# Two-layer transformer with top-k attention, stick-breaking attention and product-key experts

A Trainium2 kernel in raw Bass, and a series of changes to it. Each change is traced through the code, then its result is given.

The kernel carries 272 tokens, 16 meta tokens and two tiles of 128, through layer 0, and the two tiles through layer 1, where the meta tokens only supply keys and values; each layer is an attention block followed by a product-key expert block. Layer 0 attends with a softmax over keys picked by a small indexer, and layer 1 uses a cumulative-sum form of attention. The expert block runs in groups of 16 tokens: ids are chosen on the vector engine, rows are gathered by indirect DMA into ring slots, and the weighted sum builds up in PSUM banks 6 and 7. While one tile's groups run, the `work` table places the next tile's attention and projection pieces into 16 numbered slots per step on each engine. Every engine has its own program, and only counting semaphores order the engines against each other on the shared SBUF tiles and the eight PSUM banks.

## The inputs

The reference program's inputs, by name, type and shape:

~~~text
x: float32 [1, 256, 1024]
meta_tokens: float32 [16, 1024]
a_norm: float32 [1, 1024]
a_w_in: float32 [1, 1024, 1860]
a_q_norm: float32 [1, 128]
a_k_norm: float32 [1, 128]
a_w_o: float32 [1, 1024, 1024]
kv_norm: float32 [1024]
kv_w: float32 [1024, 512]
b_norm: float32 [1, 1024]
b_w_q: float32 [1, 1024, 1024]
b_w_o: float32 [1, 1024, 1024]
ffn_norm: float32 [2, 1024]
peer_w_q: float32 [2, 1024, 2048]
peer_subkeys: float32 [2, 2, 128, 128]
peer_u: float32 [2, 16384, 1024]
peer_v: float32 [2, 16384, 1024]
~~~

## The kernel

This version passes the check below. Parts that the changes do not touch are left out, as marked.

~~~python
from contextlib import ExitStack
import concourse.bass as bass
from concourse import mybir
F32 = mybir.dt.float32
U32 = mybir.dt.uint32
ALU = mybir.AluOpType
ACT = mybir.ActivationFunctionType
AX = mybir.AxisListType
P = 128
D = 1024
KC = D // P
META = 16
TILES = 3
NT = [META, P, P]
OFF = [0, META, META + P]
T = META + 2 * P
KEYS = [META, META + P, T]
HEADS = 8
KV = 2
GROUP = HEADS // KV
IDX_HEADS = 4
TOPK = 64
Q_COLS = HEADS * 128
A_COLS = 1860
EXPERTS = 16384
NKEYS = 128
SEL = 16
GT = 16
SCALE = 128.0 ** -0.5
IDX_SCALE = 1.0 / 16.0
EPS = 1e-6
NEG = -1.0e30
MASKED = -3.0e38
TAKEN = -3.4e38
TAKEN_BELOW = -3.2e38
WB = 6
XC = META + P
UP_STEPS = 15
class Chain:
    def __init__(self, eng, sem):
        self.eng, self.sem, self.n, self.off = eng, sem, 0, 0
    def do(self, ins):
        self.n += 1
        ins.then_inc(self.sem, 1)
        self.eng.wait_ge(self.sem, self.n + self.off)
def build(nc, x, meta, a_norm, a_w_in, a_q_norm, a_k_norm, a_w_o, kv_norm, kv_w, b_norm, b_w_q, b_w_o,
# ... lines 47 to 49 left out
    with ExitStack() as ctx:
        def sb(name, cols, dt=F32, rows=P):
            return ctx.enter_context(nc.sbuf_tensor(name, [rows, cols], dt))
        def sem(name):
            return ctx.enter_context(nc.semaphore(name))
        bank = ctx.enter_context(nc.psum_tensor("banks", [P, 8, 512], F32))
# ... lines 56 to 68 left out
        QT = qt_t[:, :].rearrange("p (c g m) -> p c g m", c=2, m=P)
        QTw = qt_t[:, :].rearrange("p (c g h t) -> p c g h t", c=2, h=HEADS, t=GT)
        dg_t = sb("diagonals", 16 * P)
        DG = dg_t[:, :].rearrange("p (k m) -> p k m", m=P)
        l_t = sb("logits", GROUP * T)
        L = l_t[:, :].rearrange("p (h k) -> p h k", k=T)
# ... lines 75 to 77 left out
        SC, WK = e_t[:, 0:T], e_t[:, T:2 * T]
# ... lines 79 to 83 left out
        PT = pt_t[:, :].rearrange("p (j m) -> p j m", m=512)
        TMP = pt_t[:, 0:1280]
# ... lines 86 to 88 left out
        PJ = {(1, "all"): qt_t[:, 0:1920], (0, "k"): qt_t[:, 1920:3840], (0, "q"): o_t[1][:, 0:Q_COLS],
              (2, "k"): re_t[:, 256:2176], (2, "q"): re_t[:, 256:2176]}
        PJ = {k: a.rearrange("p (b d) -> p b d", d=P) for k, a in PJ.items()}
        XR = sb("x_rows", D)
        XH = sb("x_norm", D)
        grow = [sb(f"ffn_gain_row{l}", D) for l in range(2)]
        V_t = sb("values", TILES * 256)
        V = V_t[:, :].rearrange("p (i d) -> p i d", d=256)
# ... lines 97 to 102 left out
        WI = WI_t[:, :].rearrange("p (i h) -> p i h", i=TILES)
        BIAS = sb("bias", T)
        BIAS0 = sb("bias_T0", META)
        LATER = sb("later", T + 1)
        rope_t = sb("rope", TILES * 48)
        RO = rope_t[:, :].rearrange("p (i c) -> p i c", c=48)
# ... lines 109 to 120 left out
        SELW = sb("select_wide", 240)
        SG = sb("select_group", P)
        XS = sb("select_tokens", P)
        QG = sb("group_queries_T", 2 * P)
# ... lines 125 to 135 left out
        OH = sb("one_hot", 2 * 256)
        id_f = sb("id_f", 3 * SEL)
        IDU = [sb(f"ids_u{p}", SEL, U32) for p in range(2)]
        IDV = [sb(f"ids_v{p}", SEL, U32) for p in range(2)]
        nb0 = sb("minus_best", 1)
        GE = sb("gate_exp", SEL)
        GS = sb("gate_sum", 2)
        GA = [sb(f"gates{p}", SEL) for p in range(2)]
        DOT = sb("dots", SEL)
        GL = sb("gelu", SEL)
        AV = sb("activations", SEL)
        SSQ = sb("sum_squares", 11)
        MS = sb("mean_squares", 11)
        RT = sb("roots", 11)
        RS = sb("rstd", 11)
# ... lines 151 to 219 left out
        NORM = {("a", 1): 0, ("a", 0): 1, ("a", 2): 2, ("f0", 1): 3, ("f0", 0): 4, ("f0", 2): 5,
                ("b", 0): 6, ("b", 1): 7, ("f1", 1): 8, ("b", 2): 9, ("f1", 2): 10}
        XTC = [2, 4, 6, 8, 10, 12, 14, 18, 20, 24, 26]
        GAIN = {"a": 0, "kv": 1, "b": 2, "f0": 3, "f1": 4}
        PARTS = {(1, "all"): 1, (0, "k"): 2, (2, "k"): 3, (0, "q"): 4, (2, "q"): 5}
        WITH_Q = {(1, "all"): 1, (0, "q"): 2, (2, "q"): 3}
        WITH_K = {(1, "all"): 1, (0, "k"): 2, (2, "k"): 3}
        ATT = {(0, 1): 0, (0, 0): 1, (0, 2): 2, (1, 1): 3, (1, 2): 4}
        STEPS = {(0, 1): 0, (0, 2): 24, (1, 1): 48, (1, 2): 84}
        STREAM = ([("a_wo", m) for m in range(8)] + [("pq0", m) for m in range(16)]) * 2 + \
                 ([("kv", m) for m in range(4)] + [("b_wq", m) for m in range(8)] +
                  [("b_wo", m) for m in range(8)] + [("pq1", m) for m in range(16)]) * 2
        EV = [sum(k not in ("a_wo", "b_wo") for k, _ in STREAM[:b]) for b in range(len(STREAM) + 1)]
        WO_CHUNK = {(0, 1): 0, (0, 2): 2, (1, 1): 4, (1, 2): 6}
        PBANK = {(1, "all"): 0, (0, "k"): 6, (2, "k"): 6, (0, "q"): 4, (2, "q"): 6}
        KBANK = [4, 2, 6]
        def turn_bank(l, i, g, j):
            return 2 * g + j if (l, i) == (0, 1) else (0, 4, 5)[j]
        def pv_bank(l, i, g):
            return 4 + g if (l, i) == (0, 1) else 3
        def logit_banks(l, i, g):
            n, keys = NT[i], KEYS[i]
            if (l, i) == (0, 1):
                return bank[:n, 2 * g:2 * g + 2, :].rearrange("p b (t k) -> p (b t) k", k=256)[:, :, :keys]
            return bank[:n, 0:4, :keys]
        def logits_at(l, i, g):
            return R4 if (l, i, g) == (0, 1, 1) else L
        PTD = {(0, 1): 0, (0, 2): 2, (1, 1): 4, (1, 2): 6}
        LOOPED = (1, 2)
        FIN = {(0, 1): 1, (0, 0): 2, (0, 2): 3, (1, 1): 4, (1, 2): 5}
        HEAD_RANGE = {"all": (0, 10), "q": (0, 8), "k": (8, 10)}
        def first_block(l, i, kind):
            at = {"wo": 0, "pq": 8} if l == 0 else {"kv": 0, "bq": 4, "wo": 12, "pq": 20}
            return STEPS[l, i] + at[kind]
        def group_no(l, i, j):
            return {(0, 1): 0, (0, 0): 8, (0, 2): 9, (1, 1): 17, (1, 2): 25}[l, i] + j
        def group_at(i, j):
            return {1: 0, 0: 8, 2: 9}[i] + j
        ROUTE = 7
        def half_work(l, i, g, slots=(0, 0, 2, 4, 6, 7)):
            return [(k, name, l, i, g) for k, name in zip(slots, ("logits", "soft_a", "soft_b", "turn", "turned", "pv"))]
        def norm_work(k, kind, i):
            return [(k, "norm", kind, i), (k + 1, "xhT", kind, i), (k + 2, "xT", kind, i)]
        def blocks_work(name, what, blocks, slots):
            return [(k, name, *what, m) for m, k in zip(blocks, slots, strict=True)]
        def attention_b(i):
            wo = [("wo", (1, i)), ("pq", (1, i))]
            return {1: ((norm_work(0, "b", 0) if i == 1 else []) + norm_work(2, "b", i) +
                        blocks_work("kv", (i,), range(0, 4), (6, 9, 11, 13)) + blocks_work("bq", (i,), range(0, 1), (15,))),
                    2: blocks_work("bq", (i,), range(1, 8), (1, 3, 5, 7, 10, 12, 14)),
                    3: half_work(1, i, 0),
                    4: half_work(1, i, 1) + blocks_work(*wo[0], range(0, 4), (8, 10, 12, 14)) +
                       [(15, "res", 1, i, 0)],
                    5: (blocks_work(*wo[0], range(4, 8), (0, 2, 4, 6)) + [(7, "res", 1, i, 1)] +
                        norm_work(8, "f1", i) + blocks_work(*wo[1], range(0, 3), (11, 13, 15))),
                    6: blocks_work(*wo[1], range(3, 11), (0, 2, 4, 6, 9, 11, 13, 15)),
                    7: blocks_work(*wo[1], range(11, 16), (0, 1, 3, 5, 6))}
        wo_a, pq_a = ("wo", (0, 2)), ("pq", (0, 2))
        work = {(0, 1, 0): [(0, "project", 0, "q"), (ROUTE + 1, "project", 2, "q")],
                (0, 1, 1): [(1, "qk", 0, "q"), (2, "qkT", 0, "q"), (3, "qk_out", 0, "q"),
                            (4, "qk", 2, "q"), (6, "qkT", 2, "q"), (6, "qk_out", 2, "q")],
                (0, 1, 2): half_work(0, 0, 0, (0, 0, 0, 1, 1, 2)) + half_work(0, 0, 1, (3, 3, 3, 4, 4, 5)),
                (0, 1, 3): half_work(0, 2, 0),
                (0, 1, 4): half_work(0, 2, 1) + blocks_work(*wo_a, range(0, 4), (8, 10, 12, 14)),
                (0, 1, 5): ([(0, "res", 0, 2, 0)] + blocks_work(*wo_a, range(4, 8), (1, 3, 5, 6)) + [(7, "res", 0, 2, 1)] +
                            norm_work(8, "f0", 0) + norm_work(10, "f0", 2) + blocks_work(*pq_a, range(0, 2), (13, 15))),
                (0, 1, 6): blocks_work(*pq_a, range(2, 10), (0, 2, 4, 6, 9, 11, 13, 15)),
                (0, 1, 7): blocks_work(*pq_a, range(10, 16), (0, 1, 3, 4, 5, 6))}
        for l, i, nxt in ((0, 2, 1), (1, 1, 2)):
            for j, steps in attention_b(nxt).items():
                work[l, i, j] = steps
        IN_ROW_BANKS = ("qkT", "logits")
        ORDER = [(0, 1), (0, 0), (0, 2), (1, 1), (1, 2)]
        GROUPS = [(l, i, j) for l, i in ORDER for j in range(8 if i else 1)]
        RING = 8
        STRIDE = 1
        def before(l, i, j):
            if not number(j):
                return l, i, j - 1
            n = group_no(l, i, j)
            return GROUPS[n - 1] if n else None
        def after(l, i, j):
            if not number(j):
                return l, i, j + 1
            n = group_no(l, i, j)
            return GROUPS[n + 1] if n + 1 < len(GROUPS) else None
        def number(n):
            return isinstance(n, int)
        def ends(l, i, j):
            return number(j) and j == (7 if i else 0)
        def walk(eng, step, chain=None, per=0):
            for l, i in ORDER:
                if (l, i) != LOOPED:
# ... lines 313 to 326 left out
        def gaps(steps, l, i, j, slot):
            if number(j):
                for k, name, *what in work.get((l, i, j), ()):
                    if k == slot and name in steps:
                        steps[name](*what)
        block = ctx.enter_context(nc.Block())
        @block.sync
        def _(sp):
# ... lines 335 to 340 left out
            for c in range(KC):
# ... lines 342 to 345 left out
                if c == 1:
                    sp.dma_start(RO[:META, 0, :], rope[0:META, :]).then_inc(s_rope, 16)
                    sp.dma_start(RO[:, 1:3, :], rope[META:T, :].rearrange("(i p) c -> p i c", p=P)).then_inc(s_rope, 16)
                    sp.dma_start(qg[:, :], a_q_norm.broadcast_to([P, P])).then_inc(s_rope, 16)
                    sp.dma_start(kg[:, :], a_k_norm.broadcast_to([P, P])).then_inc(s_rope, 16)
            for l in range(2):
                sp.dma_start(grow[l][:, :], ffn_norm[l:l + 1].broadcast_to([P, D])).then_inc(s_grow, 16)
            rows = {"a_wo": a_w_o[0], "b_wo": b_w_o[0], "pq0": peer_w_q[0], "pq1": peer_w_q[1], "kv": kv_w,
                    "b_wq": b_w_q[0]}
# ... lines 355 to 387 left out
            def gather(table, ids, k, slot):
                pool.indirect_dma_start(
                    out=ring[:, slot, :], out_offset=None, in_=table,
                    in_offset=bass.IndirectOffsetOnAxis(ap=ids[:, k:k + 1], axis=0)).then_inc(s_ld[slot], 16)
            def carry(n):
                if not number(n):
                    pool.sem_inc(s_carry, 1)
# ... lines 395 to 414 left out
            def step(l, i, j, par):
                n = group_no(l, i, j)
                for k in range(16):
                    u_rows_of(n, par, k)
                    if not (number(n) and n == 0):
                        v_rows_of(n - 1, 1 - par, k)
# ... lines 421 to 424 left out
        def _(act):
            c = Chain(act, s_actc)
            A = act.activation
            def norm(kind, i):
                k, n = NORM[kind, i], NT[i]
                if k:
                    act.wait_ge(s_xhT, 2 * k)
                if kind == "a":
                    act.wait_ge(s_x[i], 16)
                elif kind == "b":
                    act.wait_ge(s_fin, FIN[0, i])
                elif i:
                    act.wait_ge(s_res, WO_CHUNK[0 if kind == "f0" else 1, i] + 2)
                A(XH[:n, :], hx[:n, i, :], ACT.Square, accum_out=SSQ[:n, k:k + 1]).then_inc(s_ssq, 1)
                act.wait_ge(s_ms, k + 1)
                A(RT[:n, k:k + 1], MS[:n, k:k + 1], ACT.Sqrt).then_inc(s_root, 1)
                act.wait_ge(s_rstd, k + 1)
                A(XH[:n, :], hx[:n, i, :], ACT.Copy, scale=RS[:n, k:k + 1]).then_inc(s_xh, 1)
            def project(i, part):
                n, b, pj = NT[i], PBANK[i, part], PJ[i, part]
                act.wait_ge(s_proj, PARTS[i, part])
                if part != "k":
                    ins = A(pj[:n, 0:8, :], bank[:n, b:b + 2, :].rearrange("p b (h d) -> p (b h) d", d=P), ACT.Copy)
                    b += 2
                if part != "q":
                    if i == 0:
                        ins = A(pj[:n, 14, 0:64], bank[:n, b + 1, 0:64], ACT.Copy)
                    else:
                        A(pj[:n, 12:15, :].rearrange("p b d -> p (b d)")[:, 0:320], bank[:n, b + 1, 0:320], ACT.Copy)
                        ins = A(WI[:n, i, :], bank[:n, b + 1, 320:324], ACT.Copy)
                ins.then_inc(s_pj, 1)
            def qk(i, part):
                n, h0, h1 = NT[i], *HEAD_RANGE[part]
                act.wait_ge(s_hms, PARTS[i, part])
                A(hs[:n, 20 + h0:20 + h1], hs[:n, h0:h1], ACT.Sqrt).then_inc(s_hroot, 1)
            def qk_out(i, part):
                n = NT[i]
                act.wait_ge(s_qkT, PARTS[i, part])
                src = bank[:, 0:2, :].rearrange("p b (h n) -> p (b h) n", n=n) if n == P else \
                    bank[:, 0, :8 * n].rearrange("p (h n) -> p h n", n=n)
                A(qT[i][:, :, :], src, ACT.Copy).then_inc(s_qk, 1)
            def select(i):
                n = NT[i]
                act.wait_ge(s_idx, i)
                A(R4[:n, :, :KEYS[i]], bank[:n, 0:4, :KEYS[i]], ACT.Relu, scale=IDX_SCALE).then_inc(s_relu, 1)
            def soft(l, i, g):
                n, keys, t = NT[i], KEYS[i], ATT[l, i]
                u = 2 * t + g
                act.wait_ge(s_e1, u + 1)
                if l == 0:
                    z = logits_at(l, i, g)[:n, :, :keys]
                    A(z, z, ACT.Exp).then_inc(s_e2, 1)
                else:
                    c.do(A(E4[:n, :, :keys], E4[:n, :, :keys], ACT.Exp, scale=-1.0))
                    A(E4[:n, :, :keys], E4[:n, :, :keys], ACT.Ln, bias=1.0).then_inc(s_e2, 1)
                    act.wait_ge(s_e3, u - 6 + 1)
                    A(L[:n, :, :keys], L[:n, :, :keys], ACT.Exp).then_inc(s_probb, 1)
            def turned(l, i, g):
                n, u = NT[i], 2 * ATT[l, i] + g
                act.wait_ge(s_PTp, u + 1)
                A(PT[:n, i, :GROUP * n], bank[:n, turn_bank(l, i, g, i), :GROUP * n], ACT.Copy).then_inc(s_PT, 1)
            def pv(l, i, g):
                n, u = NT[i], 2 * ATT[l, i] + g
                act.wait_ge(s_pv, u + 1)
                A(oT[i][:, GROUP * g:GROUP * (g + 1), :],
                  bank[:, pv_bank(l, i, g), :GROUP * n].rearrange("p (h n) -> p h n", n=n), ACT.Copy).then_inc(s_oT, 1)
            def copied(b, dst, src):
                act.wait_ge(s_wbu, b + 1)
                return A(dst, src, ACT.Copy)
            def pq(l, i, m):
                b = first_block(l, i, "pq") + m
                with_0 = l == 0 and i == 2
                g0, g1 = (8 if with_0 else group_at(i, 0)), group_at(i, 0) + 8
                w = GT * (g1 - g0)
                copied(b, QTw[:, m % 2, g0:g1, m // 2, :],
                       bank[:, 3 + EV[b] % 3, :w].rearrange("p (g t) -> p g t", t=GT)).then_inc(s_ev, 1)
# ... lines 501 to 508 left out
                    if i == 1:
                        copied(b, V[:META, 0, d], bank[:META, k, P:2 * P])
                    copied(b, V[:, i, d], bank[:, k, :P]).then_inc(s_ev, 1)
            def bq(i, m):
                b = first_block(1, i, "bq") + m
                copied(b, qT[i][:, m, :], bank[:, 3 + EV[b] % 3, :P]).then_inc(s_ev, 1)
            gap = {"norm": norm, "project": project, "qk": qk, "qk_out": qk_out, "soft_a": soft, "turned": turned,
                   "pv": pv, "pq": pq, "kv": kv, "bq": bq}
            act.wait_ge(s_const, 1)
            for i in (1, 0, 2):
                norm("a", i)
            project(1, "all")
            qk(1, "all")
            project(0, "k")
            qk_out(1, "all")
            qk(0, "k")
            select(1)
            for g in range(2):
                soft(0, 1, g)
            project(2, "k")
            for g in range(2):
                turned(0, 1, g)
                pv(0, 1, g)
            qk(2, "k")
            norm("f0", 1)
            select(2)
            for m in range(16):
                pq(0, 1, m)
            act.wait_ge(s_ev, 16)
            def route(l, i, j):
                n = group_no(l, i, j)
                first = number(n) and n == 0
                def carry():
                    if not number(n):
                        act.sem_inc(s_carry, 1)
                r = NORM[("f0", "f1")[l], i]
                nt = NT[i]
                g = group_at(i, j)
# ... lines 547 to 551 left out
                A(QG[:, :].rearrange("p (c m) -> p c m", c=2), QT[:, :, bass.ds(g, 1), :].rearrange("p c o m -> p c (o m)"),
                  ACT.Copy).then_inc(s_QG, 1)
                if not first:
                    act.wait_ge(s_xr, n)
                    carry()
                A(XS[:nt, :].rearrange("p (h t) -> p h t", t=GT),
                  ident[:nt, bass.ds(16 * j, 16)].unsqueeze(1).broadcast_to([nt, HEADS, GT]),
                  ACT.Copy, scale=RS[:nt, r:r + 1]).then_inc(s_XS, 1)
                if not first:
                    act.wait_ge(s_IDU, n)
                act.wait_ge(s_s, n + 1)
                A(S0[:, :], bank[:, 2, 0:2 * P], ACT.Copy).then_inc(s_S, 1)
                act.wait_ge(s_best, n + 1)
                A(GE[:, :], best[:, :], ACT.Exp, bias=nb0[:, :], accum_out=GS[:, 0:1]).then_inc(s_gexp, 1)
            def step(l, i, j, par):
                n = group_no(l, i, j)
                first = number(n) and n == 0
                def carry():
                    if not number(n):
                        act.sem_inc(s_carry, 1)
# ... lines 572 to 582 left out
                for k in range(16):
                    if not first and k % 4 == 0:
                        act.wait_ge(s_vused, 16 * (n - 1) + k + 4)
                    A(DG[:, k, :], SG[:, :], ACT.Copy, scale=AV[:, k:k + 1]).then_inc(s_DG, 1)
            route(*GROUPS[0])
            walk(act, step, c, 1)
        @block.vector
        def _(dve):
# ... lines 591 to 597 left out
            def inverse_root(dst, ms, root, tmp):
                c.do(dve.reciprocal(dst, root))
                c.do(tt(tmp, ms, dst, ALU.mult))
                c.do(tt(tmp, tmp, dst, ALU.mult))
                c.do(ts(tmp, tmp, -0.5, 1.5, ALU.mult, ALU.add))
                return tt(dst, dst, tmp, ALU.mult)
            def norm(kind, i):
                k, n = NORM[kind, i], NT[i]
                dve.wait_ge(s_ssq, k + 1)
                ts(MS[:n, k:k + 1], SSQ[:n, k:k + 1], 1.0 / D, EPS, ALU.mult, ALU.add).then_inc(s_ms, 1)
                dve.wait_ge(s_root, k + 1)
                inverse_root(RS[:n, k:k + 1], MS[:n, k:k + 1], RT[:n, k:k + 1], nt_[:n, 0:1]).then_inc(s_rstd, 1)
            def xt(kind, i):
                k, n = NORM[kind, i], NT[i]
                o = META if i else 0
                if kind == "a":
                    outs = [("a", xT if i == 1 else xT2)]
                elif kind == "b":
                    outs = [("kv", xT2)] + ([("b", xT)] if i else [])
                else:
                    outs = [(kind, xT)]
                for hf in range(2):
                    dve.wait_ge(s_xhT, 2 * k + hf + 1)
                    src = bank[:, 4 + hf, :4 * n].rearrange("p (c n) -> p c n", n=n)
                    for gain, dst in outs:
                        a = GAIN[gain] * 8 + 4 * hf
                        tt(dst[:, 4 * hf:4 * hf + 4, o:o + n], src,
                           gcol[:, a:a + 4].unsqueeze(2).broadcast_to([P, 4, n]), ALU.mult).then_inc(s_xT, 1)
            def rotate(view, i, hd, at, heads):
                n = NT[i]
# ... lines 628 to 637 left out
                return tt(b, t[2], t[3], ALU.add)
            def project(i, part):
                n, b = NT[i], PBANK[i, part] + (2 if part == "all" else 0)
                dve.wait_ge(s_proj, PARTS[i, part])
                dve.tensor_copy(PJ[i, part][:n, 8:10, :], bank[:n, b, 0:256].rearrange("p (b d) -> p b d", d=P))
                dve.tensor_copy(V[:n, i, :], bank[:n, b, 256:512]).then_inc(s_pjd, 1)
            def qk(i, part):
                n, p, pj = NT[i], PARTS[i, part], PJ[i, part]
                h0, h1 = HEAD_RANGE[part]
                heads = h1 - h0
                dve.wait_ge(s_pj, p)
                if part != "q":
                    dve.wait_ge(s_pjd, WITH_K[i, part])
                qk = pj[:n, h0:h1, :]
                ms, rs, rt, tmp = (hs[:n, 10 * m + h0:10 * m + h1] for m in range(4))
                if p > 1:
                    dve.wait_ge(s_roped, p - 1)
                if (i, part) == (2, "k"):
                    dve.wait_ge(s_pv, 2)
                sq = TMP[:n, :heads * P].rearrange("p (h d) -> p h d", d=P)
                c.do(tt(sq, qk, qk, ALU.mult))
                c.do(dve.reduce_sum(ms, sq, AX.X))
                ts(ms, ms, 1.0 / P, EPS, ALU.mult, ALU.add).then_inc(s_hms, 1)
                if part != "q":
                    index = pj[:n, 12:15, :].rearrange("p b (t d) -> p (b t) d", d=64)
                    a = 0 if i else 4
                    c.do(rotate(index[:, a:5, :], i, 8, 32, 5 - a))
                    dve.tensor_copy(pj[:n, 14, 64:128], pj[:n, 14, 0:64])
                dve.wait_ge(s_hroot, p)
                c.do(inverse_root(rs, ms, rt, tmp))
                c.do(tt(qk, qk, rs.unsqueeze(2).broadcast_to([n, heads, P]), ALU.mult))
                if part != "k":
                    ins = tt(pj[:n, 0:8, :], pj[:n, 0:8, :], qg[:n, :].unsqueeze(1).broadcast_to([n, 8, P]), ALU.mult)
                if part != "q":
                    ins = tt(pj[:n, 8:10, :], pj[:n, 8:10, :], kg[:n, :].unsqueeze(1).broadcast_to([n, 2, P]), ALU.mult)
                c.do(ins)
                rotate(qk, i, 16, 0, heads).then_inc(s_roped, 1)
            def k_out(i, part):
                n, b = NT[i], KBANK[i]
                dve.wait_ge(s_qkT, PARTS[i, part])
                if n == P:
                    dve.tensor_copy(kT[:, :, OFF[i]:OFF[i] + n], bank[:, b, 0:256].rearrange("p (h n) -> p h n", n=n))
                    dve.tensor_copy(qiT[i][:, :, :], bank[:, b, 256:512].rearrange("p (h n) -> p h n", n=n))
                    c.do(dve.tensor_copy(kiT[:, OFF[i]:OFF[i] + n], bank[:, b + 1, 0:n]))
                else:
                    src = bank[:, b, :3 * n].rearrange("p (h n) -> p h n", n=n)
                    dve.tensor_copy(kT[:, :, :n], src[:, 0:2, :])
                    c.do(dve.tensor_copy(kiT[:, :n], src[:, 2, :]))
                dve.sem_inc(s_qkd, 1)
            def later(i, strict):
                a = P + META - OFF[i] + strict
                return LATER[:NT[i], a:a + KEYS[i]]
            def select(i):
                n, keys = NT[i], KEYS[i]
                dve.wait_ge(s_relu, i)
                c.do(ts(SC[:n, :keys], R4[:n, 0, :keys], WI[:n, i, 0:1], None, ALU.mult))
                for h in range(1, IDX_HEADS):
                    c.do(stt(SC[:n, :keys], R4[:n, h, :keys], WI[:n, i, h:h + 1], SC[:n, :keys], ALU.mult, ALU.add))
                c.do(tt(SC[:n, :keys], SC[:n, :keys], later(i, 0), ALU.min))
                for r in range(TOPK // 8):
                    src, dst = (SC, WK) if r % 2 == 0 else (WK, SC)
                    c.do(dve.max(m8[:n, :], src[:n, :keys]))
                    c.do(dve.match_replace(dst[:n, :keys], m8[:n, :], src[:n, :keys], TAKEN))
                c.do(ts(BIAS[:n, :keys], dst[:n, :keys], TAKEN_BELOW, NEG, ALU.is_gt, ALU.mult))
                c.do(tt(BIAS[:n, :keys], BIAS[:n, :keys], later(i, 0), ALU.min))
            def turned(l, i, g):
                n, u = NT[i], 2 * ATT[l, i] + g
                if i:
                    dve.wait_ge(s_PTp, u + 1)
                    for j in range(i):
                        kn = NT[j]
                        ins = dve.tensor_copy(PT[:kn, j, :GROUP * n], bank[:kn, turn_bank(l, i, g, j), :GROUP * n])
                    ins.then_inc(s_PTd, 1)
            def soft_a(l, i, g):
                n, keys = NT[i], KEYS[i]
                u, r = 2 * ATT[l, i] + g, 12 * g
                z = logits_at(l, i, g)[:n, :, :keys]
                dve.wait_ge(s_logit, u + 1)
                if l == 0:
                    bias = BIAS[:n, :keys] if i else BIAS0[:n, :]
                    stt(z, logit_banks(l, i, g), SCALE, bias.unsqueeze(1).broadcast_to([n, GROUP, keys]),
                        ALU.mult, ALU.add).then_inc(s_zread, 1)
                    dve.wait_ge(s_zread, u + 1)
                    c.do(dve.reduce_max(red[:n, r:r + 4], z, AX.X))
                    tt(z, z, red[:n, r:r + 4].unsqueeze(2).broadcast_to([n, GROUP, keys]), ALU.subtract).then_inc(s_e1, 1)
                else:
                    ts(z, logit_banks(l, i, g), SCALE, None, ALU.mult).then_inc(s_zread, 1)
                    dve.wait_ge(s_zread, u + 1)
                    stt(E4[:n, :, :keys], z, -1.0, z, ALU.mult, ALU.max).then_inc(s_e1, 1)
            def soft_b(l, i, g):
                n, keys = NT[i], KEYS[i]
                u, r = 2 * ATT[l, i] + g, 12 * g
                z = logits_at(l, i, g)[:n, :, :keys]
                dve.wait_ge(s_e2, u + 1)
                if l == 0:
                    c.do(dve.reduce_sum(red[:n, r + 4:r + 8], z, AX.X))
                    c.do(dve.reciprocal(red[:n, r + 8:r + 12], red[:n, r + 4:r + 8]))
                    tt(z, z, red[:n, r + 8:r + 12].unsqueeze(2).broadcast_to([n, GROUP, keys]), ALU.mult).then_inc(s_prob, 1)
                    return
                e, cs = E4[:n, :, :keys], C4[:n, :, :keys]
                c.do(stt(e, z, 0.0, e, ALU.max, ALU.add))
                mask = later(i, 1).unsqueeze(1).broadcast_to([n, GROUP, keys])
                c.do(stt(e, mask, 0.0, e, ALU.is_gt, ALU.mult))
                for h in range(GROUP):
                    ins = dve.tensor_tensor_scan(C4[:n, h, 0:keys][:, ::-1], ones[:n, :].broadcast_to([n, keys]),
                                                 E4[:n, h, 0:keys][:, ::-1], 0.0, ALU.mult, ALU.add)
                c.do(ins)
                c.do(tt(z, z, cs, ALU.subtract))
                tt(z, z, mask, ALU.min).then_inc(s_e3, 1)
            def res(l, i, m):
                q = WO_CHUNK[l, i] + m
                dve.wait_ge(s_wo, q + 1)
                d = slice(512 * m, 512 * m + 512)
                if (l, i) == (0, 2):
                    tt(hx[:META, 0, d], hx[:META, 0, d], bank[:META, 4, :], ALU.add)
                tt(hx[:, i, d], hx[:, i, d], bank[:, 3 + 2 * m, :], ALU.add).then_inc(s_res, 1)
            gap = {"norm": norm, "xT": xt, "qk": qk, "soft_a": soft_a, "soft_b": soft_b, "turned": turned, "res": res}
            for i in (1, 0, 2):
                norm("a", i)
                xt("a", i)
            dve.wait_ge(s_rope, 64)
            project(1, "all")
            qk(1, "all")
            project(0, "k")
            k_out(1, "all")
            qk(0, "k")
            k_out(0, "k")
            select(1)
            for g in range(2):
                soft_a(0, 1, g)
            for g in range(2):
                soft_b(0, 1, g)
            project(2, "k")
            for g in range(2):
                turned(0, 1, g)
            qk(2, "k")
            res(0, 1, 0)
            k_out(2, "k")
            res(0, 1, 1)
            norm("f0", 1)
            xt("f0", 1)
            select(2)
            dve.wait_ge(s_grow, 32)
            def route(l, i, j, par):
                n = group_no(l, i, j)
                def carry():
                    if not number(n):
                        dve.sem_inc(s_carry, 1)
# ... lines 786 to 817 left out
                dve.max_index(pick[:, 8:16], best[:, 8:16], cand2[:, :])
                ts(nb0[:, :], best[:, 0:1], -1.0, None, ALU.mult).then_inc(s_best, 1)
                dve.wait_ge(s_best, n + 1)
                ts(pick_a[:, 0:16], pick[:, :], 4, None, ALU.logical_shift_right)
# ... lines 822 to 832 left out
                c.do(stt(id_f[:, 32:48], id_f[:, 0:16], float(NKEYS), id_f[:, 16:32], ALU.mult, ALU.add))
                ts(IDU[par][:, :], id_f[:, 32:48], float(EXPERTS * l), None, ALU.add).then_inc(s_IDU, 1)
                dve.wait_ge(s_gexp, n + 1)
                c.do(dve.reciprocal(GS[:, 1:2], GS[:, 0:1]))
                c.do(ts(GA[par][:, :], GE[:, :], GS[:, 1:2], None, ALU.mult))
            def step(l, i, j, par):
                n = group_no(l, i, j)
                first = number(n) and n == 0
                dve.wait_ge(s_xr, n + 1)
                tt(XR[:, :], bank[:, 0:2, :].rearrange("p b n -> p (b n)"), grow[l][:, :], ALU.mult).then_inc(s_xru, 1)
                dve.wait_ge(s_xru, n + 1)
                for k in range(16):
# ... lines 845 to 858 left out
                if not first:
                    dve.wait_ge(s_DG, 16 * n)
                tt(AV[:, :], GL[:, :], GA[par][:, :], ALU.mult).then_inc(s_act, 1)
                dve.wait_ge(s_act, n + 1)
                last = before(l, i, j)
                if last and ends(*last):
                    fin(*last)
            def fin(l, i, j):
                n = NT[i]
                dve.wait_ge(s_vused, 16 * (group_no(l, i, j) + 1))
                tt(hx[:n, i, :], hx[:n, i, :], bank[:n, 6:8, :].rearrange("p b n -> p (b n)"), ALU.add).then_inc(s_fin, 1)
            route(*GROUPS[0], 0)
            walk(dve, step, c, UP_STEPS)
            fin(*GROUPS[-1])
        @block.tensor
        def _(pe):
            mm = pe.matmul
            def put(dst, src):
                return pe.transpose(dst, src, ident[:src.shape[0], :src.shape[0]])
# ... lines 878 to 880 left out
            for m in range(4):
                put(bank[:, 1, P * m:P * m + P], sk_rows[:, m, :])
            mm(bank[:, 2, 0:240], XS[:GT, :], spread[:GT, :], start=True, stop=True).then_inc(s_tr, 1)
            def xht(kind, i):
                k, n = NORM[kind, i], NT[i]
                pe.wait_ge(s_xh, k + 1)
                for hf in range(2):
                    if k:
                        pe.wait_ge(s_xT, XTC[k - 1])
                    for m in range(4):
                        cc = 4 * hf + m
                        ins = put(bank[:, 4 + hf, m * n:m * n + n], XH[:n, P * cc:P * cc + P])
                    ins.then_inc(s_xhT, 1)
            def project(i, part):
                n, b = NT[i], PBANK[i, part]
                src = xT if i == 1 else xT2
                o = META if i else 0
                if part == "k" and i == 2:
                    pe.wait_ge(s_pj, PARTS[0, "k"])
                    pe.wait_ge(s_pjd, WITH_K[0, "k"])
                pe.wait_ge(s_xT, XTC[NORM["a", i]])
                cols = []
                if part != "k":
                    cols += [(0, 512), (512, 1024)]
                if part != "q":
                    cols += [(1024, 1536), (1536, A_COLS) if i else (1792, 1856)]
                for cc in range(KC):
                    if i == 1:
                        pe.wait_ge(s_win[cc], 32)
                        if cc in (2, 5):
                            xht("a", 0 if cc == 2 else 2)
                    for m, (a, z) in enumerate(cols):
                        w = w_q[:, cc, a:z] if a < Q_COLS else w_r[:, cc, a - Q_COLS:z - Q_COLS]
                        ins = mm(bank[:n, b + m, :z - a], src[:, cc, o:o + n], w, start=cc == 0, stop=cc == KC - 1)
                ins.then_inc(s_proj, 1)
            def qk_t(i, part):
                n, pj = NT[i], PJ[i, part]
                pe.wait_ge(s_roped, PARTS[i, part])
                if part != "k":
                    for h in range(8):
                        a = h * n
                        ins = put(bank[:, a // 512, a % 512:a % 512 + n], pj[:n, h, :])
                if part != "q":
                    for m, b in enumerate((8, 9, 12, 13, 14) if i else (8, 9, 14)):
                        a = m * n
                        ins = put(bank[:, KBANK[i] + a // 512, a % 512:a % 512 + n], pj[:n, b, :])
                ins.then_inc(s_qkT, 1)
                if part == "q":
                    pe.wait_ge(s_qk, WITH_Q[i, part])
            def select(i):
                n = NT[i]
                pe.wait_ge(s_qkd, WITH_K[i, "k"] if i == 2 else WITH_K[0, "k"])
                for h in range(IDX_HEADS):
                    r = slice(64 * (h % 2), 64 * (h % 2) + 64)
                    ins = mm(bank[:n, h, :KEYS[i]], qiT[i][r, h // 2, :], kiT[r, :KEYS[i]], start=True, stop=True)
                ins.then_inc(s_idx, 1)
            def logits(l, i, g):
                n, keys = NT[i], KEYS[i]
                if l == 1 and g == 0:
                    pe.wait_ge(s_ev, EV[first_block(1, i, "wo")])
                for h in range(GROUP):
                    ins = mm(logit_banks(l, i, g)[:, h, :], qT[i][:, GROUP * g + h, :], kT[:, g, :keys], start=True, stop=True)
                ins.then_inc(s_logit, 1)
            def turn(l, i, g):
                n, u = NT[i], 2 * ATT[l, i] + g
                if l == 0:
                    pe.wait_ge(s_prob, u + 1)
                else:
                    pe.wait_ge(s_probb, u - 6 + 1)
                for j in range(i + 1):
                    for h in range(GROUP):
                        ins = put(bank[:, turn_bank(l, i, g, j), h * n:h * n + n],
                                  logits_at(l, i, g)[:n, h, OFF[j]:OFF[j] + P])
                ins.then_inc(s_PTp, 1)
            def pv(l, i, g):
                n, u = NT[i], 2 * ATT[l, i] + g
                pe.wait_ge(s_PT, u + 1)
                if i:
                    pe.wait_ge(s_PTd, PTD[l, i] + g + 1)
                for j in range(i + 1):
                    kn = NT[j]
                    ins = mm(bank[:, pv_bank(l, i, g), :GROUP * n], V[:kn, j, P * g:P * g + P], PT[:kn, j, :GROUP * n],
                             start=j == 0, stop=j == i)
                ins.then_inc(s_pv, 1)
                pe.wait_ge(s_oT, u + 1)
            def weights(b):
                pe.wait_ge(s_wb[b % WB], 16 * (b // WB + 1))
                return wb[:, b % WB, :, :]
            def copies(b):
                e = EV[b]
                if e >= 3:
                    pe.wait_ge(s_ev, e - 2)
                return 3 + e % 3
            def wo(l, i, m):
                b = first_block(l, i, "wo") + m
                if (l, i) == (0, 2) and m == 4:
                    pe.wait_ge(s_res, WO_CHUNK[l, i] + 1)
                w = weights(b)
                d = slice(P * (m % 4), P * (m % 4) + P)
                for h in range(HEADS):
                    ins = mm(bank[:, 3 + 2 * (m // 4), d], oT[i][:, h, :], w[:, h, :], start=h == 0, stop=h == HEADS - 1)
                if (l, i) == (0, 2):
                    for h in range(HEADS):
                        ins = mm(bank[:META, 4, d], oT[0][:, h, :], w[:, h, :], start=h == 0, stop=h == HEADS - 1)
                ins.then_inc(s_wbu, 1)
                if m % 4 == 3:
                    pe.wait_ge(s_wbu, b + 1)
                    pe.sem_inc(s_wo, 1)
            def pq(l, i, m):
                o, w = (0, META + P) if (l, i) == (0, 2) else (META, P)
                if m == 0:
                    pe.wait_ge(s_xT, XTC[NORM[("f0", "f1")[l], i]])
                b = first_block(l, i, "pq") + m
                k, ws = copies(b), weights(b)
                for cc in range(KC):
                    ins = mm(bank[:, k, :w], ws[:, cc, :], xT[:, cc, o:o + w], start=cc == 0, stop=cc == KC - 1)
                ins.then_inc(s_wbu, 1)
            def kv(i, m):
# ... lines 999 to 1005 left out
                else:
# ... lines 1007 to 1009 left out
                    if i == 1:
                        for cc in range(KC):
                            ins = mm(bank[:META, k, P:2 * P], xT2[:, cc, 0:META], ws[:, cc, :], start=cc == 0,
                                     stop=cc == KC - 1)
                ins.then_inc(s_wbu, 1)
            def bq(i, m):
                b = first_block(1, i, "bq") + m
                k, ws = copies(b), weights(b)
                for cc in range(KC):
                    ins = mm(bank[:, k, :P], ws[:, cc, :], xT[:, cc, META:META + P], start=cc == 0, stop=cc == KC - 1)
                ins.then_inc(s_wbu, 1)
            gap = {"xhT": xht, "project": project, "qkT": qk_t, "logits": logits, "turn": turn, "pv": pv, "wo": wo,
                   "pq": pq, "kv": kv, "bq": bq}
            pe.wait_ge(s_setup, 1)
            xht("a", 1)
            project(1, "all")
            project(0, "k")
            qk_t(1, "all")
            pe.wait_ge(s_xT, XTC[2])
            qk_t(0, "k")
            pe.wait_ge(s_qk, 1)
            select(1)
            pe.wait_ge(s_relu, 1)
            for g in range(2):
                logits(0, 1, g)
            project(2, "k")
            for g in range(2):
                turn(0, 1, g)
                pv(0, 1, g)
            for m in range(4):
                wo(0, 1, m)
            qk_t(2, "k")
            for m in range(4, 8):
                wo(0, 1, m)
            select(2)
            xht("f0", 1)
            pe.wait_ge(s_relu, 2)
            for m in range(16):
# ... lines 1048 to 1073 left out
            def v_sum(n, k):
                slot = RING + k % RING
                pe.wait_ge(s_DG, 16 * n + k + 1)
                pe.wait_ge(s_ld[slot], 16 * (2 * n + k // RING + 1))
                for m in range(2):
                    ins = mm(bank[:, 6 + m, :], DG[:, k, :], ring[:, slot, 512 * m:512 * m + 512],
                             start=False, stop=False, skip_group_check=True)
                ins.then_inc(s_vused, 1)
# ... lines 1082 to 1098 left out
_INS = ["x", "meta_tokens", "a_norm", "a_w_in", "a_q_norm", "a_k_norm", "a_w_o", "kv_norm", "kv_w", "b_norm",
# ... lines 1100 to 1109 left out
def kernel(**inputs):
# ... lines 1111 to 1116 left out
    for name in _INS + ["rope"]:
        a = _rope_table() if name == "rope" else _np.ascontiguousarray(inputs[name])
        arrays[f"in_{name}_dram"] = a
        args.append(nc.dram_tensor(f"in_{name}_dram", a.shape, _mybir.dt.from_np(a.dtype), kind="ExternalInput").ap())
    args.append(nc.dram_tensor("out_0_dram", (1, 2 * P, D), F32, kind="ExternalOutput").ap())
# ... lines 1122 to 1125 left out
~~~

## The check

Each version is built for the chip and then run in the instruction-level simulator with its race detector on. The run must end, and the outputs must be finite and agree with the reference within bounds. A version can fail by a data race (a PSUM bank conflict among them), a semaphore race, a deadlock, NaN or inf, wrong values, a read of memory that it has not written, or a refusal by the build. The simulator fills memory that was never written with NaN and refuses most reads of bytes that still belong to an earlier tile.

## Change 1, to the kernel above

~~~diff
--- before.py
+++ after.py
@@ -242,6 +242,8 @@
             if (l, i) == (0, 1):
                 return bank[:n, 2 * g:2 * g + 2, :].rearrange("p b (t k) -> p (b t) k", k=256)[:, :, :keys]
             return bank[:n, 0:4, :keys]
+        def weights_at(l, i, g):
+            return XH[:, :].rearrange("p (j m) -> p j m", m=512) if (l, i, g) == (0, 1, 1) else PT
         def logits_at(l, i, g):
             return R4 if (l, i, g) == (0, 1, 1) else L
         PTD = {(0, 1): 0, (0, 2): 2, (1, 1): 4, (1, 2): 6}
@@ -482,7 +484,7 @@
             def turned(l, i, g):
                 n, u = NT[i], 2 * ATT[l, i] + g
                 act.wait_ge(s_PTp, u + 1)
-                A(PT[:n, i, :GROUP * n], bank[:n, turn_bank(l, i, g, i), :GROUP * n], ACT.Copy).then_inc(s_PT, 1)
+                A(weights_at(l, i, g)[:n, i, :GROUP * n], bank[:n, turn_bank(l, i, g, i), :GROUP * n], ACT.Copy).then_inc(s_PT, 1)
             def pv(l, i, g):
                 n, u = NT[i], 2 * ATT[l, i] + g
                 act.wait_ge(s_pv, u + 1)
@@ -528,6 +530,7 @@
             project(2, "k")
             for g in range(2):
                 turned(0, 1, g)
+            for g in range(2):
                 pv(0, 1, g)
             qk(2, "k")
             norm("f0", 1)
@@ -706,7 +709,7 @@
                     dve.wait_ge(s_PTp, u + 1)
                     for j in range(i):
                         kn = NT[j]
-                        ins = dve.tensor_copy(PT[:kn, j, :GROUP * n], bank[:kn, turn_bank(l, i, g, j), :GROUP * n])
+                        ins = dve.tensor_copy(weights_at(l, i, g)[:kn, j, :GROUP * n], bank[:kn, turn_bank(l, i, g, j), :GROUP * n])
                     ins.then_inc(s_PTd, 1)
             def soft_a(l, i, g):
                 n, keys = NT[i], KEYS[i]
@@ -1035,6 +1038,7 @@
             project(2, "k")
             for g in range(2):
                 turn(0, 1, g)
+            for g in range(2):
                 pv(0, 1, g)
             for m in range(4):
                 wo(0, 1, m)
~~~

The change adds `weights_at`, which places group 1's turned weights of (0, 1) in `XH`, uses it in both `turned` functions, and splits the turn and `pv` loops on the scalar and tensor engines. Two things are to be checked: whether `XH` is free from the last "a" transposes until `norm("f0", 1)`, and whether the tensor engine's `pv` reads each group's weights from the buffer `turned` wrote.

`norm("a", 2)` fills `XH`, `xht("a", 2)` transposes it, and the vector engine's `xt` then brings `s_xT` to 6. The tensor engine passes `pe.wait_ge(s_xT, XTC[2])`, with `XTC[2]` equal to 6, before either `turn`. Both group 1 `turned` writers wait for `s_PTp` 2, which comes after that line. `norm("f0", 1)` stands behind the scalar engine's `pv(0, 1, 1)`. `XH` is free over the span, and its 1024 columns hold j = 0 and j = 1.

Group 0's `turned` calls write `PT`, and group 1's write `XH`. The tensor engine's `pv` still takes `PT[:kn, j, :GROUP * n]` as its moving operand for both groups. `pv(0, 1, 1)` waits for `s_PT` 2 and `s_PTd` 2, which announce `XH`, and then multiplies columns 128 to 255 of `V` by `PT`, where the weights of heads 0 to 3 still stand.

All waits are met, so the program ends. Heads 4 to 7 of `oT[1]` are built with the weights of heads 0 to 3, and `wo` and `res` carry them into `hx`.

Verdict: it gives wrong values.

Result: the version gave wrong values.

~~~text
output 0 (1, 256, 1024): relative error 8.194e-01 (under 2e-2 is asked for); farthest at (0, 101, 1007): -14.15877628326416 for 10.800673484802246
~~~

## Change 2, to the kernel above

~~~diff
--- before.py
+++ after.py
@@ -242,6 +242,8 @@
             if (l, i) == (0, 1):
                 return bank[:n, 2 * g:2 * g + 2, :].rearrange("p b (t k) -> p (b t) k", k=256)[:, :, :keys]
             return bank[:n, 0:4, :keys]
+        def weights_at(l, i, g):
+            return XH[:, :].rearrange("p (j m) -> p j m", m=512) if (l, i, g) == (0, 1, 1) else PT
         def logits_at(l, i, g):
             return R4 if (l, i, g) == (0, 1, 1) else L
         PTD = {(0, 1): 0, (0, 2): 2, (1, 1): 4, (1, 2): 6}
@@ -482,7 +484,7 @@
             def turned(l, i, g):
                 n, u = NT[i], 2 * ATT[l, i] + g
                 act.wait_ge(s_PTp, u + 1)
-                A(PT[:n, i, :GROUP * n], bank[:n, turn_bank(l, i, g, i), :GROUP * n], ACT.Copy).then_inc(s_PT, 1)
+                A(weights_at(l, i, g)[:n, i, :GROUP * n], bank[:n, turn_bank(l, i, g, i), :GROUP * n], ACT.Copy).then_inc(s_PT, 1)
             def pv(l, i, g):
                 n, u = NT[i], 2 * ATT[l, i] + g
                 act.wait_ge(s_pv, u + 1)
@@ -528,6 +530,7 @@
             project(2, "k")
             for g in range(2):
                 turned(0, 1, g)
+            for g in range(2):
                 pv(0, 1, g)
             qk(2, "k")
             norm("f0", 1)
@@ -706,7 +709,7 @@
                     dve.wait_ge(s_PTp, u + 1)
                     for j in range(i):
                         kn = NT[j]
-                        ins = dve.tensor_copy(PT[:kn, j, :GROUP * n], bank[:kn, turn_bank(l, i, g, j), :GROUP * n])
+                        ins = dve.tensor_copy(weights_at(l, i, g)[:kn, j, :GROUP * n], bank[:kn, turn_bank(l, i, g, j), :GROUP * n])
                     ins.then_inc(s_PTd, 1)
             def soft_a(l, i, g):
                 n, keys = NT[i], KEYS[i]
@@ -959,10 +962,11 @@
                     pe.wait_ge(s_PTd, PTD[l, i] + g + 1)
                 for j in range(i + 1):
                     kn = NT[j]
-                    ins = mm(bank[:, pv_bank(l, i, g), :GROUP * n], V[:kn, j, P * g:P * g + P], PT[:kn, j, :GROUP * n],
+                    ins = mm(bank[:, pv_bank(l, i, g), :GROUP * n], V[:kn, j, P * g:P * g + P], weights_at(l, i, g)[:kn, j, :GROUP * n],
                              start=j == 0, stop=j == i)
                 ins.then_inc(s_pv, 1)
-                pe.wait_ge(s_oT, u + 1)
+                if (l, i, g) != (0, 1, 0):
+                    pe.wait_ge(s_oT, u + 1)
             def weights(b):
                 pe.wait_ge(s_wb[b % WB], 16 * (b // WB + 1))
                 return wb[:, b % WB, :, :]
~~~

The change keeps group 1's turned weights of (0, 1) in `XH` for writers and reader, runs both scalar `turned` calls before `pv`, and drops one `s_oT` wait. Two things are to be checked: whether the tensor engine reaches `turn(0, 1, 1)` without needing group 0's `s_oT`, and whether bank 4 and `XH` keep their contents until their last readers finish.

The tensor engine still issues `turn`, `pv`, `turn`, `pv`. `turn(0, 1, 0)` gives `s_PTp` 1, the first `turned` calls give `s_PT` 1 and `s_PTd` 1, and `pv(0, 1, 0)` gives `s_pv` 1. The guard `if (l, i, g) != (0, 1, 0):` skips the `s_oT` wait, so `turn(0, 1, 1)` needs only `s_prob` 2 from `soft_b`. It gives `s_PTp` 2, for which the scalar engine waits in its second `turned`. Then `pv(0, 1, 1)` gives `s_pv` 2 and waits for `s_oT` 2, which the two scalar `pv` calls supply. No circle forms.

`pv(0, 1, 0)` writes bank 4. `turn(0, 1, 1)` writes banks 2 and 3, `pv(0, 1, 1)` bank 5, and `wo` comes after `s_oT` 2, so bank 4 is copied out first. `XH` is written after `s_PTp` 2, hence after `pe.wait_ge(s_xT, XTC[2])` closed the last "a" transposes. `norm("f0", 1)` rewrites it after the scalar `pv(0, 1, 1)` saw `s_pv` 2, when its reader had finished.

Verdict: it passes the check.

Result: the version passed the check.

## Change 3, to the kernel above

~~~diff
--- before.py
+++ after.py
@@ -268,10 +268,10 @@
                         blocks_work("kv", (i,), range(0, 4), (6, 9, 11, 13)) + blocks_work("bq", (i,), range(0, 1), (15,))),
                     2: blocks_work("bq", (i,), range(1, 8), (1, 3, 5, 7, 10, 12, 14)),
                     3: half_work(1, i, 0),
-                    4: half_work(1, i, 1) + blocks_work(*wo[0], range(0, 4), (8, 10, 12, 14)) +
-                       [(15, "res", 1, i, 0)],
-                    5: (blocks_work(*wo[0], range(4, 8), (0, 2, 4, 6)) + [(7, "res", 1, i, 1)] +
-                        norm_work(8, "f1", i) + blocks_work(*wo[1], range(0, 3), (11, 13, 15))),
+                    4: half_work(1, i, 1) + blocks_work(*wo[0], range(0, 3), (10, 12, 14)),
+                    5: (blocks_work(*wo[0], range(3, 5), (0, 1)) + [(2, "res", 1, i, 0)] +
+                        blocks_work(*wo[0], range(5, 8), (2, 4, 5)) + [(6, "res", 1, i, 1)] +
+                        norm_work(7, "f1", i) + blocks_work(*wo[1], range(0, 3), (11, 13, 15))),
                     6: blocks_work(*wo[1], range(3, 11), (0, 2, 4, 6, 9, 11, 13, 15)),
                     7: blocks_work(*wo[1], range(11, 16), (0, 1, 3, 5, 6))}
         wo_a, pq_a = ("wo", (0, 2)), ("pq", (0, 2))
~~~

The change moves the layer-1 output-projection blocks, both `res` calls and the "f1" norm to other slots of steps 4 and 5. Two things are to be checked: whether each `res` finds its `s_wo` increment issued at a slot the tensor engine reaches without waiting on that `res`, and whether banks 3 and 5 are unused by other work from the first `wo` block until `res` reads them.

`wo` raises `s_wo` only when `m % 4 == 3`. Block 3 now sits at slot 0 of step 5 and block 7 at slot 5, while the two `res` calls sit at slots 2 and 6. With `WO_CHUNK` 4 or 6 they wait for 5 and 6, or 7 and 8, each raised at an earlier slot. The `s_res` wait inside `wo` is guarded by `(l, i) == (0, 2)`, so no layer-1 block waits on a `res`. `norm` at slot 7 finds both `s_res` counts, and `xhT` and `xT` follow at 8 and 9.

Bank 3 was last used by `pv(1, i, 1)` at slot 7 of step 4, whose `s_oT` wait shows it copied out before block 0 at slot 10. For i = 2, `turn` used bank 5 for j = 2, and its copy precedes that `pv`; for i = 1, the last `bq` copy out of bank 5 precedes `logits(1, i, 0)`, which waits for `s_ev`. From slot 10 to slot 6 the table holds only `wo` and `res`. At slot 2, `res` reads bank 3 while block 5 writes bank 5. `xht` reuses bank 5 only after `s_xh`, and the first `pq` block waits for `s_xT`; both follow the two `res` calls.

Verdict: it passes the check.

Result: the version passed the check.

## Change 4, on top of change 2

~~~diff
--- before.py
+++ after.py
@@ -1039,6 +1039,7 @@
             project(2, "k")
             for g in range(2):
                 turn(0, 1, g)
+            for g in range(2):
                 pv(0, 1, g)
             for m in range(4):
                 wo(0, 1, m)
~~~

The change makes the tensor engine issue both `turn(0, 1, g)` calls before both `pv(0, 1, g)` calls. Two things are to be checked: whether group 0's weights in `PT` stay intact until `pv(0, 1, 0)` has read them while group 1 is copied out, and whether the order of `s_PTp`, `s_PT`, `s_pv` and `s_oT` lets every engine advance.

`weights_at` gives `PT` for group 0 and `XH` for (0, 1, 1). The scalar and vector `turned` calls of group 1 therefore write `XH` only, however early `s_PTp` 2 arrives. The next writer of `PT` is `TMP` in the vector engine's `qk(2, "k")`, behind `dve.wait_ge(s_pv, 2)`, when `pv(0, 1, 0)` has read it. The two `turn` calls use banks 0 and 1, then 2 and 3, and `pv` uses 4 and 5. `XH` itself is free, because the tensor engine passed `pe.wait_ge(s_xT, XTC[2])` before both turns.

The tensor engine needs `s_prob` 1 and 2, which the vector engine raises in `soft_b` before any `turned`. It then gives `s_PTp` 1 and 2. Both scalar `turned` calls give `s_PT` 2, and the vector ones give `s_PTd` 2, without needing a `pv`. `pv(0, 1, 0)` waits for no `s_oT`, `pv(0, 1, 1)` follows, and `s_pv` reaches 2. The scalar `pv` calls then raise `s_oT` to 2, the one remaining wait, and bank 4 stays untouched until that point.

Verdict: it passes the check.

Result: the version passed the check.

## Change 5, on top of change 3

~~~diff
--- before.py
+++ after.py
@@ -256,8 +256,8 @@
         def group_at(i, j):
             return {1: 0, 0: 8, 2: 9}[i] + j
         ROUTE = 7
-        def half_work(l, i, g, slots=(0, 0, 2, 4, 6, 7)):
-            return [(k, name, l, i, g) for k, name in zip(slots, ("logits", "soft_a", "soft_b", "turn", "turned", "pv"))]
+        def half_work(l, i, g, slots=(1, 1, 4, 5, 6)):
+            return [(k, name, l, i, g) for k, name in zip(slots, ("logits", "soft", "turn", "turned", "pv"))]
         def norm_work(k, kind, i):
             return [(k, "norm", kind, i), (k + 1, "xhT", kind, i), (k + 2, "xT", kind, i)]
         def blocks_work(name, what, blocks, slots):
@@ -277,11 +277,12 @@
         wo_a, pq_a = ("wo", (0, 2)), ("pq", (0, 2))
         work = {(0, 1, 0): [(0, "project", 0, "q"), (ROUTE + 1, "project", 2, "q")],
                 (0, 1, 1): [(1, "qk", 0, "q"), (2, "qkT", 0, "q"), (3, "qk_out", 0, "q"),
-                            (4, "qk", 2, "q"), (6, "qkT", 2, "q"), (6, "qk_out", 2, "q")],
-                (0, 1, 2): half_work(0, 0, 0, (0, 0, 0, 1, 1, 2)) + half_work(0, 0, 1, (3, 3, 3, 4, 4, 5)),
+                            (3, "qk", 2, "q"), (5, "qkT", 2, "q"), (5, "qk_out", 2, "q")],
+                (0, 1, 2): half_work(0, 0, 0, (0, 0, 1, 1, 2)) + half_work(0, 0, 1, (3, 3, 4, 4, 5)),
                 (0, 1, 3): half_work(0, 2, 0),
-                (0, 1, 4): half_work(0, 2, 1) + blocks_work(*wo_a, range(0, 4), (8, 10, 12, 14)),
-                (0, 1, 5): ([(0, "res", 0, 2, 0)] + blocks_work(*wo_a, range(4, 8), (1, 3, 5, 6)) + [(7, "res", 0, 2, 1)] +
+                (0, 1, 4): half_work(0, 2, 1) + blocks_work(*wo_a, range(0, 3), (10, 12, 14)),
+                (0, 1, 5): (blocks_work(*wo_a, range(3, 4), (0,)) + [(1, "res", 0, 2, 0)] +
+                            blocks_work(*wo_a, range(4, 8), (2, 3, 5, 6)) + [(7, "res", 0, 2, 1)] +
                             norm_work(8, "f0", 0) + norm_work(10, "f0", 2) + blocks_work(*pq_a, range(0, 2), (13, 15))),
                 (0, 1, 6): blocks_work(*pq_a, range(2, 10), (0, 2, 4, 6, 9, 11, 13, 15)),
                 (0, 1, 7): blocks_work(*pq_a, range(10, 16), (0, 1, 3, 4, 5, 6))}
@@ -512,7 +513,7 @@
             def bq(i, m):
                 b = first_block(1, i, "bq") + m
                 copied(b, qT[i][:, m, :], bank[:, 3 + EV[b] % 3, :P]).then_inc(s_ev, 1)
-            gap = {"norm": norm, "project": project, "qk": qk, "qk_out": qk_out, "soft_a": soft, "turned": turned,
+            gap = {"norm": norm, "project": project, "qk": qk, "qk_out": qk_out, "soft": soft, "turned": turned,
                    "pv": pv, "pq": pq, "kv": kv, "bq": bq}
             act.wait_ge(s_const, 1)
             for i in (1, 0, 2):
@@ -523,9 +524,9 @@
             qk_out(1, "all")
             qk(0, "k")
             select(1)
+            project(2, "k")
             for g in range(2):
                 soft(0, 1, g)
-            project(2, "k")
             for g in range(2):
                 turned(0, 1, g)
                 pv(0, 1, g)
@@ -729,12 +730,22 @@
                 u, r = 2 * ATT[l, i] + g, 12 * g
                 z = logits_at(l, i, g)[:n, :, :keys]
                 dve.wait_ge(s_e2, u + 1)
+                c.do(dve.reduce_sum(red[:n, r + 4:r + 8], z, AX.X))
+                c.do(dve.reciprocal(red[:n, r + 8:r + 12], red[:n, r + 4:r + 8]))
+                tt(z, z, red[:n, r + 8:r + 12].unsqueeze(2).broadcast_to([n, GROUP, keys]), ALU.mult).then_inc(s_prob, 1)
+            def soft(l, i, g):
+                n, keys = NT[i], KEYS[i]
+                u = 2 * ATT[l, i] + g
+                z, e, cs = logits_at(l, i, g)[:n, :, :keys], E4[:n, :, :keys], C4[:n, :, :keys]
                 if l == 0:
-                    c.do(dve.reduce_sum(red[:n, r + 4:r + 8], z, AX.X))
-                    c.do(dve.reciprocal(red[:n, r + 8:r + 12], red[:n, r + 4:r + 8]))
-                    tt(z, z, red[:n, r + 8:r + 12].unsqueeze(2).broadcast_to([n, GROUP, keys]), ALU.mult).then_inc(s_prob, 1)
+                    soft_a(l, i, g)
+                    soft_b(l, i, g)
                     return
-                e, cs = E4[:n, :, :keys], C4[:n, :, :keys]
+                dve.wait_ge(s_logit, u + 1)
+                ts(z, logit_banks(l, i, g), SCALE, None, ALU.mult).then_inc(s_zread, 1)
+                dve.wait_ge(s_zread, u + 1)
+                stt(e, z, -1.0, z, ALU.mult, ALU.max).then_inc(s_e1, 1)
+                dve.wait_ge(s_e2, u + 1)
                 c.do(stt(e, z, 0.0, e, ALU.max, ALU.add))
                 mask = later(i, 1).unsqueeze(1).broadcast_to([n, GROUP, keys])
                 c.do(stt(e, mask, 0.0, e, ALU.is_gt, ALU.mult))
@@ -751,7 +762,7 @@
                 if (l, i) == (0, 2):
                     tt(hx[:META, 0, d], hx[:META, 0, d], bank[:META, 4, :], ALU.add)
                 tt(hx[:, i, d], hx[:, i, d], bank[:, 3 + 2 * m, :], ALU.add).then_inc(s_res, 1)
-            gap = {"norm": norm, "xT": xt, "qk": qk, "soft_a": soft_a, "soft_b": soft_b, "turned": turned, "res": res}
+            gap = {"norm": norm, "xT": xt, "qk": qk, "soft": soft, "turned": turned, "res": res}
             for i in (1, 0, 2):
                 norm("a", i)
                 xt("a", i)
@@ -763,11 +774,11 @@
             qk(0, "k")
             k_out(0, "k")
             select(1)
+            project(2, "k")
             for g in range(2):
                 soft_a(0, 1, g)
             for g in range(2):
                 soft_b(0, 1, g)
-            project(2, "k")
             for g in range(2):
                 turned(0, 1, g)
             qk(2, "k")
@@ -907,8 +918,6 @@
                 for cc in range(KC):
                     if i == 1:
                         pe.wait_ge(s_win[cc], 32)
-                        if cc in (2, 5):
-                            xht("a", 0 if cc == 2 else 2)
                     for m, (a, z) in enumerate(cols):
                         w = w_q[:, cc, a:z] if a < Q_COLS else w_r[:, cc, a - Q_COLS:z - Q_COLS]
                         ins = mm(bank[:n, b + m, :z - a], src[:, cc, o:o + n], w, start=cc == 0, stop=cc == KC - 1)
@@ -1023,6 +1032,8 @@
             pe.wait_ge(s_setup, 1)
             xht("a", 1)
             project(1, "all")
+            xht("a", 0)
+            xht("a", 2)
             project(0, "k")
             qk_t(1, "all")
             pe.wait_ge(s_xT, XTC[2])
~~~

The change merges the vector engine's gap softmax halves into `soft`, shifts slots, moves `project(2, "k")` before the first softmax on two engines, and moves two `xht` calls after `project(1, "all")`. Two things are to be checked: whether the early writes to `PJ[2, "k"]` avoid live data in `re_t`, and whether every wait at the new slots is met by work issued at the same or earlier slots.

`PJ[2, "k"]` is `re_t[:, 256:2176]` in blocks of 128. The vector engine writes blocks 8 and 9, columns 1280 to 1535; the scalar engine writes 320 columns from block 12, columns 1792 to 2111. They now have to survive the logits in `R4` until `qk(2, "k")`. The kernel printed above, which passes the check, issues these copies behind `s_proj` alone, unordered against the write to `R4` in `soft_b(0, 1, 1)`; the race detector admits that only if the part of `R4` that `soft_b` writes, the same that `turn(0, 1, 1)` reads, lies outside those columns. `E4` and `C4` serve layer 1 only.

The tensor engine's `project(2, "k")` needs `s_pj` 2, `s_pjd` 2 and `s_xT` 6, no softmax, so both early waits for `s_proj` 3 clear. `project(1, "all")` needs only `s_win` and `s_xT` 2, so it reaches the moved `xht` calls.

In the gaps, `logits` and both `soft` halves share a slot and trade `s_e1`, `s_e2` and `s_e3` in turn; `turn`, `turned` and `pv` follow, by default at 4, 5 and 6. The `qk`, `qkT` and `qk_out` entries keep their order. Block 3 at slot 0 feeds `res` at 1, whose `s_res` 3 releases block 4 at 2.

Verdict: it passes the check.

Result: the version passed the check.

## Change 6, on top of change 5

~~~diff
--- before.py
+++ after.py
@@ -524,9 +524,9 @@
             qk_out(1, "all")
             qk(0, "k")
             select(1)
-            project(2, "k")
             for g in range(2):
                 soft(0, 1, g)
+            project(2, "k")
             for g in range(2):
                 turned(0, 1, g)
                 pv(0, 1, g)
@@ -713,18 +713,13 @@
                 n, keys = NT[i], KEYS[i]
                 u, r = 2 * ATT[l, i] + g, 12 * g
                 z = logits_at(l, i, g)[:n, :, :keys]
+                bias = BIAS[:n, :keys] if i else BIAS0[:n, :]
                 dve.wait_ge(s_logit, u + 1)
-                if l == 0:
-                    bias = BIAS[:n, :keys] if i else BIAS0[:n, :]
-                    stt(z, logit_banks(l, i, g), SCALE, bias.unsqueeze(1).broadcast_to([n, GROUP, keys]),
-                        ALU.mult, ALU.add).then_inc(s_zread, 1)
-                    dve.wait_ge(s_zread, u + 1)
-                    c.do(dve.reduce_max(red[:n, r:r + 4], z, AX.X))
-                    tt(z, z, red[:n, r:r + 4].unsqueeze(2).broadcast_to([n, GROUP, keys]), ALU.subtract).then_inc(s_e1, 1)
-                else:
-                    ts(z, logit_banks(l, i, g), SCALE, None, ALU.mult).then_inc(s_zread, 1)
-                    dve.wait_ge(s_zread, u + 1)
-                    stt(E4[:n, :, :keys], z, -1.0, z, ALU.mult, ALU.max).then_inc(s_e1, 1)
+                stt(z, logit_banks(l, i, g), SCALE, bias.unsqueeze(1).broadcast_to([n, GROUP, keys]),
+                    ALU.mult, ALU.add).then_inc(s_zread, 1)
+                dve.wait_ge(s_zread, u + 1)
+                c.do(dve.reduce_max(red[:n, r:r + 4], z, AX.X))
+                tt(z, z, red[:n, r:r + 4].unsqueeze(2).broadcast_to([n, GROUP, keys]), ALU.subtract).then_inc(s_e1, 1)
             def soft_b(l, i, g):
                 n, keys = NT[i], KEYS[i]
                 u, r = 2 * ATT[l, i] + g, 12 * g
~~~

The change moves the scalar engine's `project(2, "k")` after its two `soft` calls, keeps the vector engine's before the softmax, and reduces `soft_a` to its layer-0 path. Two things are to be checked: whether the differing orders on the two engines leave every wait on `s_proj`, `s_e1` and `s_e2` satisfiable, and whether writes to `PJ[2, "k"]` miss the logits in `R4`.

The tensor engine issues `logits`, `project(2, "k")` and then the turns. Its `project(2, "k")` waits for `s_pj` 2, `s_pjd` 2 and `s_xT` 6, so `s_proj` reaches 3 without any softmax. The vector engine meets it, copies bank 6, and `soft_a` raises `s_e1` to 1 and 2. The scalar `soft` calls answer with `s_e2` 1 and 2, and only then copy bank 7 and raise `s_pj` to 3. `soft_b` needs `s_e2` alone, and `s_pj` 3 is first asked for in `qk(2, "k")`, after the turns. `soft_a` is called as `soft_a(0, 1, g)` and under `if l == 0:`, so its layer-0 path suffices.

The vector copy fills columns 1280 to 1535 of `re_t` before group 1's logits enter `R4`; the scalar copy fills 1792 to 2111 after their `Exp`. The kernel printed above, which passes the check, makes both copies behind `s_proj` alone while `R4` still awaits `turn(0, 1, 1)`. Nothing there orders the copies behind the write to `R4` in `soft_b(0, 1, 1)`, and its race detector refuses unordered writes to the same bytes, so the part of `R4` in use shares none of these columns, and either order keeps both.

Verdict: it passes the check.

Result: the version passed the check.

## Change 7, on top of change 5

~~~diff
--- before.py
+++ after.py
@@ -713,18 +713,13 @@
                 n, keys = NT[i], KEYS[i]
                 u, r = 2 * ATT[l, i] + g, 12 * g
                 z = logits_at(l, i, g)[:n, :, :keys]
+                bias = BIAS[:n, :keys] if i else BIAS0[:n, :]
                 dve.wait_ge(s_logit, u + 1)
-                if l == 0:
-                    bias = BIAS[:n, :keys] if i else BIAS0[:n, :]
-                    stt(z, logit_banks(l, i, g), SCALE, bias.unsqueeze(1).broadcast_to([n, GROUP, keys]),
-                        ALU.mult, ALU.add).then_inc(s_zread, 1)
-                    dve.wait_ge(s_zread, u + 1)
-                    c.do(dve.reduce_max(red[:n, r:r + 4], z, AX.X))
-                    tt(z, z, red[:n, r:r + 4].unsqueeze(2).broadcast_to([n, GROUP, keys]), ALU.subtract).then_inc(s_e1, 1)
-                else:
-                    ts(z, logit_banks(l, i, g), SCALE, None, ALU.mult).then_inc(s_zread, 1)
-                    dve.wait_ge(s_zread, u + 1)
-                    stt(E4[:n, :, :keys], z, -1.0, z, ALU.mult, ALU.max).then_inc(s_e1, 1)
+                stt(z, logit_banks(l, i, g), SCALE, bias.unsqueeze(1).broadcast_to([n, GROUP, keys]),
+                    ALU.mult, ALU.add).then_inc(s_zread, 1)
+                dve.wait_ge(s_zread, u + 1)
+                c.do(dve.reduce_max(red[:n, r:r + 4], z, AX.X))
+                tt(z, z, red[:n, r:r + 4].unsqueeze(2).broadcast_to([n, GROUP, keys]), ALU.subtract).then_inc(s_e1, 1)
             def soft_b(l, i, g):
                 n, keys = NT[i], KEYS[i]
                 u, r = 2 * ATT[l, i] + g, 12 * g
@@ -918,6 +913,8 @@
                 for cc in range(KC):
                     if i == 1:
                         pe.wait_ge(s_win[cc], 32)
+                        if cc in (2, 5):
+                            xht("a", 0 if cc == 2 else 2)
                     for m, (a, z) in enumerate(cols):
                         w = w_q[:, cc, a:z] if a < Q_COLS else w_r[:, cc, a - Q_COLS:z - Q_COLS]
                         ins = mm(bank[:n, b + m, :z - a], src[:, cc, o:o + n], w, start=cc == 0, stop=cc == KC - 1)
@@ -1032,8 +1029,6 @@
             pe.wait_ge(s_setup, 1)
             xht("a", 1)
             project(1, "all")
-            xht("a", 0)
-            xht("a", 2)
             project(0, "k")
             qk_t(1, "all")
             pe.wait_ge(s_xT, XTC[2])
~~~

The change reduces `soft_a` to its layer-0 path and moves `xht("a", 0)` and `xht("a", 2)` into the chunk loop of `project(1, "all")`. Two things are to be checked: whether `soft_a` is called only for layer 0, and whether the transposes inside the loop leave the open accumulation in banks 0 to 3 intact and wait only on work the other engines can finish.

`soft_a` is called at two places: the loop with `soft_a(0, 1, g)`, and inside `soft` under `if l == 0:`. The vector engine's `gap` table lists `soft`, not `soft_a`, and layer 1 runs its own `ts` and `stt` there, with one increment each of `s_zread` and `s_e1`. Every call of the shortened function has `l` equal to 0.

`project(1, "all")` accumulates four column ranges in banks 0 to 3 over eight chunks. `xht` writes banks `4 + hf`, that is 4 and 5. The Trainium skill, "PSUM — Partial Sum Buffer", says a starting matmul clears the bits of its own 2 KiB bank only, so the open sums survive. The new columns land in `xT2`, while this projection reads `xT`.

At chunk 2 the engine waits for `s_xh` 2 and `s_xT` 2. `norm("a", 0)` needs `s_xhT` 2, given by `xht("a", 1)`. At chunk 5 it waits for `s_xh` 3 and `s_xT` 4, which need `s_xhT` 4 from chunk 2. All three norms precede `project(1, "all")` on the scalar and vector engines, so none waits for `s_proj`.

Verdict: it passes the check.

Result: the version passed the check.
